# A change to a kernel

A Trainium2 kernel in raw Bass. Each change is traced through the code before it is run; then its result is given, and at the end why.

## The inputs

From the reference program:

~~~python
D_MODEL = 1024
BATCH = 1
SEQ = 512
DEPTH = 2
CHUNK = 64
N_MIXERS = 2
N_CONV_LAYERS = (DEPTH + 1) // 2
N_SSD_LAYERS = DEPTH // 2
N_MOD = 6
EPS = 1e-6
SC_WIDTH = 3
M_EXPAND = 2
M_D_INNER = M_EXPAND * D_MODEL
M_HEAD_DIM = 64
M_N_HEADS = M_D_INNER // M_HEAD_DIM
M_N_GROUPS = 8
M_HEADS_PER_GROUP = M_N_HEADS // M_N_GROUPS
M_D_STATE = 128
M_CONV_WIDTH = 4
M_CONV_DIM = M_D_INNER + 2 * M_N_GROUPS * M_D_STATE
M_IN_DIM = M_D_INNER + M_CONV_DIM + M_N_HEADS
SSD_CHUNK = CHUNK
D_FF = -(-8 * D_MODEL // (3 * 256)) * 256
DEPTH_2 = 1
ATTN_HEAD_DIM = 64
ATTN_WIDTH = D_MODEL // 2
ATTN_HEADS = ATTN_WIDTH // ATTN_HEAD_DIM
LEFT_CHUNKS = 8
BAND = (LEFT_CHUNKS + 1) * CHUNK
REL_CLIP = 128
N_REL = 2 * REL_CLIP + 1
DN_HEAD_DIM = 128
DN_WIDTH = D_MODEL - ATTN_WIDTH
DN_HEADS = DN_WIDTH // DN_HEAD_DIM
CONV_WIDTH = 4
MIX_WIDTH = ATTN_WIDTH + DN_WIDTH
IN_PROJ_WIDTH = 3 * ATTN_WIDTH + 4 * DN_WIDTH + 2 * DN_HEADS
PEER_HEADS = 8
PEER_KEY_DIM = 256
N_KEYS = 128
def setup_inputs(seed=0):
    out = dict(first_inputs(seed))
    for name, value in second_inputs(seed + 1).items():
        if name != "x":
            out[name + "_2"] = value
    return out
def setup_inputs(seed=0):
    import zlib
    import numpy as np
    out = dict(_drawn_inputs(seed))
    spreads = {}
    factors = {'m_conv_b': 5.794,
     'm_d': 3.007,
     'm_norm_g': 21.043,
     'norm1_gain_2': 8.0,
     'attn_q_gain_2': 8.0,
     'attn_k_gain_2': 8.0,
     'attn_out_gain_2': 64.0,
     'dn_a_log_2': 3.987,
     'dn_dt_bias_2': 3.005,
     'dn_out_gain_2': 22.99,
     'norm2_gain_2': 42.302,
     'peer_query_gain_2': 41.256,
     'attn_rel_bias_2': 5.626}
    for name, (base, spread) in spreads.items():
        noise = np.random.default_rng([zlib.crc32(name.encode()), seed]).standard_normal(out[name].shape)
        drawn = base * np.exp(spread * noise) if base else spread * noise
        out[name] = jnp.asarray(drawn.astype(out[name].dtype))
    for name, factor in factors.items():
        out[name] = (out[name] * factor).astype(out[name].dtype)
    return out
~~~

## The kernel

This version passes the check below. Parts that the changes do not touch are left out, as marked.

~~~python
from contextlib import ExitStack
import concourse.bass as bass
from concourse import mybir
ALU = mybir.AluOpType
ACT = mybir.ActivationFunctionType
F32 = mybir.dt.float32
F32R = mybir.dt.float32r
U32 = mybir.dt.uint32
AX_X = mybir.AxisListType.X
D = 1024
S = 512
FF = 2816
# ... lines 13 to 36 left out
    def tick(self, key):
        self.n += 1
        self.value[key] = self.n
        return self.sem, 1
    def at(self, key):
        return self.sem, self.value.get(key, 0)
# ... lines 43 to 48 left out
    def tick(self, key, slot=0):
        self.n[slot] += 16
        self.value[key] = (self.sems[slot], self.n[slot])
        return self.sems[slot], 16
    def at(self, key):
        return self.value.get(key, (self.sems[0], 0))
class Ring:
    def __init__(self, items, book):
        self.items, self.no, self.keys = items, {}, []
        book.append(self)
    def begin(self):
        self.keys = []
    def claim(self, key):
        self.no[key] = len(self.keys)
        self.keys.append(key)
        return self.items[self.no[key] % len(self.items)]
# ... lines 65 to 76 left out
    def claim(self, key, banks):
        i = self.turn.get(banks, 0)
        self.turn[banks] = i + 1
        b = banks[i % len(banks)]
        self.where[key] = (b, self.n[b])
        self.n[b] += 1
        return self.aps[b]
    def __getitem__(self, key):
        return self.aps[self.where.get(key, (0, 0))[0]]
    def vacant(self, key):
        b, n = self.where[key]
        return self.sems[b], n
    def release(self, key):
        return self.sems[self.where.get(key, (0, 0))[0]], 1
    def done(self, key):
        b, n = self.where.get(key, (0, -1))
        return self.sems[b], n + 1
class Unissued:
    def then_inc(self, sem, value):
        return self
class Engine:
    def __init__(self, e):
        self.e, self.known = e, {}
    def wait_ge(self, sem, value):
        if value > self.known.get(sem.name, 0):
            self.known[sem.name] = value
            if self.e is not None:
                self.e.wait_ge(sem, value)
    def mm(self, o, a, b, start=True, stop=True, skip=False):
        if self.e is None:
            return Unissued()
        return self.e.matmul(o, a, b, start=start, stop=stop, skip_group_check=skip)
# ... lines 109 to 112 left out
    def act(self, o, a, func, bias=0.0, scale=1.0, accum=None):
        if self.e is None:
            return Unissued()
        if accum is None:
            return self.e.activation(o, a, func, bias=bias, scale=scale)
        return self.e.activation(o, a, func, bias=bias, scale=scale, accum_out=accum)
    def tt(self, o, a, b, op):
        if self.e is None:
            return Unissued()
        return self.e.tensor_tensor(o, a, b, op)
    def ts(self, o, a, s1, op0, s2=None, op1=None):
        if self.e is None:
            return Unissued()
        if op1 is None:
            return self.e.tensor_scalar(o, a, s1, None, op0)
        return self.e.tensor_scalar(o, a, s1, s2, op0, op1)
    def stt(self, o, a, s, b, op0, op1):
        if self.e is None:
            return Unissued()
        return self.e.scalar_tensor_tensor(out=o, in0=a, scalar=s, in1=b, op0=op0, op1=op1)
# ... lines 133 to 142 left out
    def copy(self, o, a):
        return Unissued() if self.e is None else self.e.tensor_copy(o, a)
    def recip(self, o, a):
        return Unissued() if self.e is None else self.e.reciprocal(o, a)
    def red(self, o, a, op):
        return Unissued() if self.e is None else self.e.tensor_reduce(o, a, AX_X, op)
# ... lines 149 to 157 left out
def drive(*programs):
    live = list(programs)
    while live:
        live = [g for g in live if next(g, True) is None]
def build(nc, t, out):
    ctx = ExitStack()
    with ctx:
        book = []
        new_sem = lambda name: ctx.enter_context(nc.semaphore(name))
        signal = lambda name: Signal(new_sem(name), book)
# ... lines 168 to 170 left out
        psum = ctx.enter_context(nc.psum_tensor("psum", [128, 8, 512], F32))
# ... lines 172 to 176 left out
        at = [0]
# ... lines 178 to 220 left out
        ps = Psum([psum[:, i, :] for i in range(8)], [new_sem(f"bank{i}_free") for i in range(8)], book)
        ga = Psum(tmp[3:6], [new_sem(f"ga{i}_free") for i in range(3)], book)
# ... lines 223 to 498 left out
        at[0] = BASE
# ... lines 500 to 549 left out
        at[0] = BASE
# ... lines 551 to 587 left out
        at[0] = BASE
# ... lines 589 to 641 left out
            def done(ins):
                step[0] += 1
                ins.then_inc(*sig.tick((tag, "soft", step[0])))
                e.wait_ge(*sig.at((tag, "soft", step[0])))
# ... lines 646 to 755 left out
        def dve_ssd_a(e, n):
# ... lines 757 to 764 left out
            e.tt(quads(segb[p]), quads(ps[k2]), cstok[:, c, hs].unsqueeze(2).broadcast_to([128, 4, 128]),
                 ALU.subtract).then_inc(*s_seg.tick(n))
            e.tt(cbm[p], ps[k1][:, 0:128], tri, ALU.mult)
            e.wait_ge(*s_seg.at(n))
            e.ts(segb[p], segb[p], 0.0, ALU.min).then_inc(*s_min.tick(n))
# ... lines 770 to 777 left out
        def act_ssd_a(e, n):
# ... lines 779 to 789 left out
            e.act(btk[p], ps[k1][:, 128:256], ACT.Copy).then_inc(*ps.release(k1))
# ... lines 791 to 825 left out
        def dve_ssd_b(e, n):
# ... lines 827 to 832 left out
            if c == 3:
                e.wait_ge(*s_y.at(n))
                for u in range(2):
                    kk = 2 * g + u
                    e.stt(xs[:, kk, :], xs[:, kk, :], cc("md", kk), ps["sy", g, u], ALU.mult, ALU.add).then_inc(
                        *ps.release(("sy", g, u)))
            elif c:
# ... lines 840 to 844 left out
                e.tt(kept, ps["ss", g, c][:, 0:256], kept, ALU.add).then_inc(*ps.release(("ss", g, c)))
        def act_ssd_b(e, n):
            g, c = ITS[n]
            if c == 0:
                e.wait_ge(*s_st.at(n))
                e.act(st[g % 2], ps["ss", g, 0][:, 0:256], ACT.Copy).then_inc(*ps.release(("ss", g, 0)))
# ... lines 851 to 855 left out
        def act_norm_pair(e, g):
            for u in range(2):
                e.wait_ge(*ga.done(("z", 2 * g + u)))
                act_square(e, ("zn", g, u), xs[:, 2 * g + u, :])
            act_rstd(e, ("zn", g), rst[g % 2])
        def dve_norm_pair(e, g):
            dve_rstd(e, ("zn", g), ("zn", g, 1), 256, rst[g % 2])
            e.wait_ge(*rs_ok.at(("zn", g)))
            for u in range(2):
                kk = 2 * g + u
                e.stt(xs[:, kk, :], xs[:, kk, :], cc("mng", kk), rst[g % 2], ALU.mult, ALU.mult).then_inc(
# ... lines 867 to 875 left out
        def act_z(e, kk):
            act_ahead(e)
            b = ga.claim(("z", kk), (0, 1, 2))
            e.wait_ge(*ga.vacant(("z", kk)))
# ... lines 880 to 883 left out
        def dve_z(e, kk):
            dve_ahead(e)
            e.wait_ge(*ps.done(("z", kk)))
            e.tt(xs[:, kk, :], xs[:, kk, :], ga["z", kk], ALU.mult).then_inc(*ga.release(("z", kk)))
# ... lines 888 to 923 left out
        at[0] = hi_at
        o_f, o_r = [tiles(a, 16) for a in take_r(8192)]
        ol_r = tiles(take_r(8192, xs_at)[1], 16)
        def act_o(e):
            for kk in range(16):
                e.wait_ge(*n_ok.at(kk))
                e.act(o_r[:, kk, :], xs[:, kk, :], ACT.Copy).then_inc(*o_hi.tick(kk))
        def dve_o(e):
            for kk in range(16):
                e.wait_ge(*o_hi.at(kk))
                e.tt(ol_r[:, kk, :], xs[:, kk, :], o_f[:, kk, :], ALU.subtract).then_inc(*o_lo.tick(kk))
        orhs = lambda k: (o_r[:, k, :], ol_r[:, k, :])
        half_of = lambda f: slice(256 * f, 256 * f + 256)
        part = [slice(128 * j, 128 * j + 128) for j in range(4)]
        pairs = lambda a: a.rearrange("p (k n) -> p k n", k=2)
        merge = lambda a: a.rearrange("p k n -> p (k n)")
        v4 = lambda a: a.rearrange("p (h n) -> p h n", h=4)
        bc = lambda a: a.unsqueeze(2).broadcast_to([128, 4, 128])
        each = lambda a: a.unsqueeze(1).broadcast_to([128, 4, 128])
        tail = view("tail", LOW, WORDS - LOW, F32)
        t_at = [0]
        def room(n):
            a = t_at[0]
            t_at[0] += n
            assert t_at[0] <= WORDS - LOW, t_at[0]
# ... lines 949 to 958 left out
        keys = tiles(room(256), 2)
        iota, qrs = room(16), room(32)
        vals = tiles(room(256), 16)
        vidx = tiles(room(256).bitcast(U32), 16)
        vif = tiles(room(256), 16)
        tv = tiles(room(128), 8)
        tpos = tiles(room(128).bitcast(U32), 8)
        tab = room(128).bitcast(U32)
        taf, ea = room(128), room(128)
        sm8 = room(16)
        gates = [room(128) for _ in range(2)]
        eidx = [room(128).bitcast(U32) for _ in range(2)]
        dots = [room(GG) for _ in range(8)]
        halo = tiles(room(36), 12)
        pair_of = lambda a: a.rearrange("p (c h) -> p c h", c=2)
        btok, gtok, eg, eb, wk, gl = [pair_of(room(8)) for _ in range(6)]
# ... lines 975 to 981 stand in the diff
        PT = [tiles(over[:, 7680 + 512 * i:8192 + 512 * i], 4) for i in range(2)]
        Q, K, V, Z = [tiles(over[:, 1024 * i:1024 * i + 1024], 4) for i in range(4)]
        SB = [over[:, 2048:4096], over[:, 0:2048]]
        nine = lambda a: [a[:, 512 * i:512 * i + 512] for i in range(9)]
        kv_mem = tail[:, 3584:7680]
        spare_set = [kv_mem[:, 512 * i:512 * i + 512] for i in range(8)] + [merge(H[:, 4:6, :])]
        first_set = [m[:, 512 * i:512 * i + 512] for m in ring_mem[0:3] for i in range(4)][0:9]
        SETS = [nine(over[:, 4096:8704]), first_set, nine(over[:, 4096:8704]), spare_set]
# ... lines 990 to 995 left out
        HB, AVB, ATB, QGB, SCB, QSB = (2, 3, 4, 5, 6, 7), (2,), (3, 4), (4, 5, 6), (2, 3), (7,)
        PJB = ((0, 1, 5, 6, 7), (5, 6, 7))
        rel_in, lvl_in, key_in = landed("rel_landed"), landed("levels_landed"), landed("keys_landed", 2)
        t_h, q_ok, rel_ok, keys_ok = [
            signal(n) for n in ("h_tail", "qk_normed", "rel_masked", "keys_scaled")]
        s_ok, s_max, s_e, s_nrm, s_t, av_ok, aog_ok = [
            signal(n) for n in ("scores", "score_max", "probs", "probs_normed", "probs_turned", "att_values",
                                "att_normed")]
        ba_act, ba_dve, ba_pe = signal("ba_act"), signal("ba_dve"), signal("ba_pe")
        d_conv, d_silu, d_ok = signal("dn_conv"), signal("dn_silu"), signal("dn_normed")
# ... lines 1006 to 1012 stand in the diff
        def par(*programs):
            live = list(programs)
            while live:
                live = [g for g in live if next(g, True) is None]
                if live:
                    yield
        def wait_steps(n):
            for _ in range(n):
                yield
        def some(steps, n):
            for _ in range(n):
                next(steps, None)
# ... lines 1025 to 1048 left out
        def act_norm(e, i, f):
            for s in range(8):
                for m in ((0, 1), (2,), (3,))[s] if s < 3 else ():
# ... lines 1052 to 1054 left out
                    e.act(pairs(b), xT[:, 2 * m:2 * m + 2, half_of(f)], ACT.Square).then_inc(*sq_ok.tick(("tn", i, f, m)))
# ... lines 1056 to 1061 left out
        def dve_norm(e, i, f):
            for s in range(8):
                if s == 3:
                    dve_rstd(e, ("tn", i, f), ("tn", i, f, 3), D, rst[0][:, 0:256], 256)
                for k in range(4 * (s - 5), 4 * (s - 5) + 4) if s in (5, 6) else ():
# ... lines 1067 to 1071 left out
                    e.stt(hrows(k), xT[:, k, half_of(f)], pre(i, k), rst[0][:, 0:256], ALU.mult, ALU.mult).then_inc(
# ... lines 1073 to 1075 left out
        def pe_qkv(e, f):
            for s in range(15):
# ... lines 1078 to 1094 left out
                elif 8 <= n < 12:
# ... lines 1096 to 1101 left out
                    ins.then_inc(*ga.release(("v", f, n)))
                yield
        def act_qkv(e, f):
            for s in range(15):
                n = s - 1
                if 0 <= n < 12:
                    e.wait_ge(*gemm.at(pc["qkv", f, n]))
                    o = ps["qkv", f, n][:, 0:256]
                    if n < 8:
# ... lines 1111 to 1114 left out
                        e.act(sq[key][:, half_of(n % 2)], o, ACT.Square).then_inc(*sq_ok.tick(("rn", f, n)))
                        e.act(qk_at(n, f), o, ACT.Copy).then_inc(*ps.release(("qkv", f, n)))
                    else:
                        b = ga.claim(("v", f, n), (0, 1, 2))
                        e.wait_ge(*ga.vacant(("v", f, n)))
                        e.act(b[:, 0:256], o, ACT.Copy).then_inc(*ps.release(("qkv", f, n)))
                n = s - 3
                if 8 <= n < 12:
                    m = n - 8
                    e.wait_ge(*ga.done(("v", f, n)))
                    e.act(vtok[:, 2 * f:2 * f + 2, 128 * m:128 * m + 128], pairs(ps["vt", f, n][:, 0:256]),
                          ACT.Copy).then_inc(*ps.release(("vt", f, n)))
# ... lines 1127 to 1189 left out
        def act_att(e, f):
            for s in range(22):
                n = s - 4
                if 0 <= n < 16:
# ... lines 1194 to 1197 left out
                    e.act(PT[n % 2][:, 0:c + 1, :], ps["ap", f, n][:, 0:128 * c + 128].rearrange("p (j n) -> p j n", n=128),
                          ACT.Copy).then_inc(*ps.release(("ap", f, n)))
# ... lines 1200 to 1205 left out
                if n in (7, 15):
                    i = n // 8
                    e.wait_ge(*av_ok.at((f, n)))
                    e.act(qT[:, :, part[i]], v4(ps["av", f, i]), ACT.Copy).then_inc(*ps.release(("av", f, i)))
                yield
        def dve_att(e, f):
            mask_rel(e, f)
            for s in range(22):
                n = s - 2
                if 0 <= n < 16:
# ... lines 1216 to 1219 left out
                    e.ts(b[:, 0:L], b[:, 0:L], s4[:, 3:4], ALU.mult).then_inc(*s_nrm.tick((f, n, 1)))
                n = s - 1
                if 0 <= n < 16:
# ... lines 1223 to 1229 left out
                    if L > 256:
                        e.ts(b[:, 0:L - 256], ps["as", f, n][:, 0:L - 256], 0.125, ALU.mult, T[:, h, 0:1],
                             ALU.add).then_inc(*s_max.tick((f, n, 2)))
                    e.stt(b[:, L - near:L], ps["as", f, n][:, L - near:L], 0.125, T[:, h, 256 - near:256], ALU.mult,
                          ALU.add).then_inc(*ps.release(("as", f, n)))
# ... lines 1235 to 1237 left out
                    e.red(s4[:, 0:1], b[:, 0:L], ALU.max).then_inc(*s_max.tick((f, n, 0)))
                    e.wait_ge(*s_max.at((f, n, 0)))
                    e.ts(s4[:, 1:2], s4[:, 0:1], -1.0, ALU.mult).then_inc(*s_max.tick((f, n, 1)))
# ... lines 1241 to 1248 left out
        def act_aog(e, f):
            for m in range(2):
# ... lines 1251 to 1253 left out
                e.act(b, merge(qT[:, 2 * m:2 * m + 2, :]), ACT.Square).then_inc(*sq_ok.tick(("aog", f, m)))
# ... lines 1255 to 1257 left out
        def dve_aog(e, f):
# ... lines 1259 to 1262 left out
            for k in range(4):
                e.stt(qT[:, k, :], qT[:, k, :], cc("aog", k), rst[0][:, 0:256], ALU.mult, ALU.mult).then_inc(
# ... lines 1265 to 1302 left out
        def act_dnp(e, f):
            for s in range(18):
# ... lines 1305 to 1317 left out
                if s == 5:
                    e.wait_ge(*ba_pe.at((f, "turned")))
                    e.act(flat(btok), ps["bt", f][:, 0:8], ACT.Copy).then_inc(*ps.release(("bt", f)))
                    e.act(flat(gtok), ps["gt", f][:, 0:8], ACT.Copy).then_inc(*ps.release(("gt", f)))
# ... lines 1322 to 1327 left out
                if 0 <= d < 12:
                    key = "dn", f, d
                    b = ga.claim(key, (0, 1, 2))
                    e.wait_ge(*ga.vacant(key))
                    e.wait_ge(*gemm.at(pc[key]))
                    e.act(b[:, 0:256], ps[key][:, 0:256], ACT.Copy).then_inc(*ps.release(key))
                d = s - 3
                if 0 <= d < 12:
                    key = "dn", f, d
                    dst = dn_at(d)
                    e.wait_ge(*ga.done(key))
                    e.act(dst, dst, ACT.Silu).then_inc(*d_silu.tick((f, d)))
                    if d < 8:
# ... lines 1341 to 1345 left out
                        e.act(sq[k2][:, half_of(d % 2)], dst, ACT.Square).then_inc(*sq_ok.tick(("dnn", f, d)))
# ... lines 1347 to 1358 left out
        def dve_dnp(e, f):
            for s in range(18):
                if s == 2:
                    if f == 0:
                        e.wait_ge(*ba_act.at("nega"))
                        e.ts(d_nega[32:36, :], d_nega[32:36, :], -1.0, ALU.mult).then_inc(*ba_dve.tick("nega"))
                    softplus_dve(e, gT, soft, ba_act.at((f, "exp")), ba_dve, f)
                    e.ts(gT, gT, d_nega[32:36, 0:1], ALU.mult).then_inc(*ba_dve.tick((f, "g")))
# ... lines 1367 to 1370 left out
                if 0 <= d < 12:
                    key = "dn", f, d
                    b, y = ga[key], dn_at(d)
                    w = lambda tap: col[:, COL["dcw"] + 12 * tap + d:COL["dcw"] + 12 * tap + d + 1]
                    e.wait_ge(*ps.done(key))
# ... lines 1376 to 1382 stand in the diff
                        if f:
                            e.stt(y[:, 0:n], halo[:, d, 3 - n:3], w(tap), y[:, 0:n], ALU.mult, ALU.add).then_inc(
                                *d_conv.tick((key, tap, "edge")))
                        e.stt(y[:, n:256], b[:, 0:256 - n], w(tap), y[:, n:256], ALU.mult, ALU.add).then_inc(
                            *(d_conv.tick((key, tap)) if tap else ga.release(key)))
# ... lines 1388 to 1393 left out
                if s in (14, 15):
                    for g in (2 * (s - 14), 2 * (s - 14) + 1):
                        e.wait_ge(*rs_ok.at(("dnn", f, g)))
                        x = merge((Q, K)[g // 2][:, 2 * (g % 2):2 * (g % 2) + 2, :])
                        e.stt(x, x, 128.0 ** -0.5 if g < 2 else 1.0, R4[g], ALU.mult, ALU.mult).then_inc(
                            *d_ok.tick((f, g)))
                yield
        own = lambda c: (c // 2, part[c % 2], SETS[c])
# ... lines 1402 to 1404 left out
        def pe_invert(e, c):
            f, cs, (Lt, Xb, Db, dcy, DT, A_, Ktk, Vtk, GB) = own(c)
# ... lines 1407 to 1419 left out
            for h in range(4):
                ins = e.mm(o[:, part[h]], btok[:, j, h:h + 1].broadcast_to([128, 128]), ident)
# ... lines 1422 to 1493 left out
        def dve_invert(e, c):
# ... lines 1495 to 1499 left out
            e.tt(v4(dcy), each(gt_), bc(gtok[:, j, :]), ALU.mult).then_inc(*i_dve.tick((c, "gt")))
# ... lines 1501 to 1507 left out
            e.tt(v4(dcy), v4(dcy), each(tri), ALU.mult).then_inc(*i_dve.tick((c, "decay")))
# ... lines 1509 to 1517 left out
            e.tt(v4(Lt), v4(Lt), each(tris), ALU.mult).then_inc(*i_dve.tick((c, "L")))
# ... lines 1519 to 1522 left out
            e.tt(v4(Xb), v4(ps["lt", c]), each(lvl[:, 0, :]), ALU.mult).then_inc(*ps.release(("lt", c)))
            e.wait_ge(*ps.done(("lt", c)))
            e.tt(v4(Db), each(ident), v4(Xb), ALU.subtract).then_inc(*i_dve.tick((c, "D")))
            yield
            e.wait_ge(*i_pe.at((c, "xt")))
            e.stt(v4(DT), v4(ps["xt", c]), -1.0, each(ident), ALU.mult, ALU.add).then_inc(*ps.release(("xt", c)))
            yield
            for lev in range(1, 7):
                x, k1, k2 = ("x", c, lev), ("d", c, lev), ("dt", c, lev)
                e.wait_ge(*i_pe.at(x))
                e.tt(v4(Xb), v4(ps[x]), each(lvl[:, lev, :]), ALU.mult).then_inc(*ps.release(x))
# ... lines 1534 to 1536 left out
                if lev < 6:
                    e.wait_ge(*d_at(c, lev - 1))
                    e.tt(Db, Db, ps[k1], ALU.subtract).then_inc(*ps.release(k1))
                e.tt(DT, DT, ps[k2], ALU.subtract).then_inc(*ps.release(k2))
# ... lines 1541 to 1579 left out
        def act_advance(e, c):
# ... lines 1581 to 1585 left out
            e.act(Vn, ps["vn", c], ACT.Copy).then_inc(*ps.release(("vn", c)))
            yield
            e.wait_ge(*a_pe.at((c, "o")))
            e.act(mixd[:, :, cs], v4(ps["o", c]), ACT.Copy).then_inc(*ps.release(("o", c)))
            if c == 0:
                e.wait_ge(*a_pe.at((0, "kv")))
                e.act(Sst, ps["kv", 0], ACT.Copy).then_inc(*ps.release(("kv", 0)))
            yield
        def dve_advance(e, c):
            f, cs, (Lt, Xb, Db, dcy, DT, A_, Ktk, Vtk, GB) = own(c)
            j = c % 2
            if c:
# ... lines 1598 to 1602 left out
                e.tt(Rb, Vtk, Rb, ALU.subtract).then_inc(*a_dve.tick((c, "R")))
            yield
            yield
            if c in (1, 2):
# ... lines 1607 to 1611 left out
                e.tt(Sst, ps["kv", c], Sst, ALU.add).then_inc(*ps.release(("kv", c)))
# ... lines 1613 to 1630 left out
        def dve_post(e, f):
# ... lines 1632 to 1637 left out
            for g in range(2):
                e.wait_ge(*rs_ok.at(("dm", f, g)))
                y = merge(mixd[:, 2 * g:2 * g + 2, :])
                e.stt(y, y, cc("dog"), rst[g], ALU.mult, ALU.mult).then_inc(*mix_ok.tick((f, g, 0)))
            yield
            for g in range(2):
                y = merge(mixd[:, 2 * g:2 * g + 2, :])
                e.wait_ge(*mix_ok.at((f, g, 0)))
                e.wait_ge(*ps.done(("dz", f, 3)))
                e.tt(y, y, merge(Z[:, 2 * g:2 * g + 2, :]), ALU.mult).then_inc(*mix_ok.tick((f, g)))
# ... lines 1648 to 1659 left out
        def dve_wo(e, f):
            if f == 0:
                dve_derived_post(e, 4)
            for s in range(9):
                if s:
                    key = "wo", f, s - 1
                    x = xT[:, s - 1, half_of(f)]
# ... lines 1667 to 1669 left out
                    e.stt(x, ps[key][:, 0:256], post(4, s - 1), x, ALU.mult, ALU.add).then_inc(*ps.release(key))
                yield
        def pe_pq(e, f):
            for s in range(20):
                if s < 16:
                    key = "pq", f, s
                    o = ps.claim(key, QGB)
                    e.wait_ge(*ps.vacant(key))
                    pe_plain(e, pc[key], o[:, 0:256], hrows, (lambda k: t_h.at((5, f, k))) if s == 0 else None)
                n = s - 2
                if 0 <= n < 16:
                    if n % 4 == 0:
                        for j in range(2):
                            ps.claim(("sc", 2 * f + j, n // 4), SCB)
                            e.wait_ge(*ps.vacant(("sc", 2 * f + j, n // 4)))
                    e.wait_ge(*keys_ok.at(1))
                    e.wait_ge(*ps.done(("pq", f, n)))
                    for j in range(2):
                        ins = e.mm(ps["sc", 2 * f + j, n // 4][:, part[n % 4]], ga["pq", f, n][:, part[j]], keys[:, n % 2, :])
                    ins.then_inc(*ga.release(("pq", f, n)))
                    if n == 0:
                        ps.claim(("qs", f), QSB)
                        e.wait_ge(*ps.vacant(("qs", f)))
                    if n % 2:
                        b = sq["pq", f, n // 2]
                        e.wait_ge(*sq_ok.at(("pq", f, n)))
# ... lines 1696 to 1699 left out
                        ins.then_inc(*sq.release(("pq", f, n // 2)))
                yield
        def act_pq(e, f):
            for s in range(20):
                n = s - 1
                if 0 <= n < 16:
                    key = "pq", f, n
                    if n % 2 == 0:
                        sq.claim(("pq", f, n // 2), (0, 1, 2))
                        e.wait_ge(*sq.vacant(("pq", f, n // 2)))
                    b = sq["pq", f, n // 2]
                    e.wait_ge(*gemm.at(pc[key]))
                    e.act(b[:, half_of(n % 2)], ps[key][:, 0:256], ACT.Square).then_inc(*sq_ok.tick(key))
                    b = ga.claim(key, (0, 1, 2))
# ... lines 1714 to 1724 stand in the diff
                    e.act(q, q, ACT.Ln).then_inc(*ln_ok.tick(("qs", f)))
                    e.wait_ge(*ln_ok.at(("qs", f)))
                    e.act(q, q, ACT.Exp, scale=-0.5).then_inc(*q_rs.tick(f))
                yield
        def dve_pq(e, f):
            for s in range(20):
                if s == 0 and f == 0:
                    e.wait_ge(*key_in.at("keys"))
                    for u in range(2):
                        e.ts(keys[:, u, :], keys[:, u, :], cc("pqg", u), ALU.mult).then_inc(*keys_ok.tick(u))
                if s == 18:
                    e.wait_ge(*sq.done(("pq", f, 7)))
                    e.ts(qrs[:, 16 * f:16 * f + 16], ps["qs", f][:, 0:16], 1.0 / 256, ALU.mult, EPS,
                         ALU.add).then_inc(*ps.release(("qs", f)))
                yield
# ... lines 1740 to 1750 left out
        def act_tok(e, c):
            yield
            for u in range(2):
# ... lines 1754 to 1756 left out
                e.act(htk[c % 2][:, 512 * u:512 * u + 512], ps["htk", c, u], ACT.Copy).then_inc(*ps.release(("htk", c, u)))
                yield
        def dve_top16(e, c, name, a, s, v, x):
            e.vmax(v[:, 0:8], s).then_inc(*k_dve.tick((c, name, a, 0)))
            e.wait_ge(*k_dve.at((c, name, a, 0)))
            e.vindex(x[:, 0:8], v[:, 0:8], s).then_inc(*k_dve.tick((c, name, a, 1)))
            e.wait_ge(*k_dve.at((c, name, a, 1)))
            e.vdrop(s, v[:, 0:8], s).then_inc(*k_dve.tick((c, name, a, 2)))
            e.wait_ge(*k_dve.at((c, name, a, 2)))
            e.vmax(v[:, 8:16], s).then_inc(*k_dve.tick((c, name, a, 3)))
# ... lines 1767 to 1833 stand in the diff
            e.recip(sm8[:, 8:16], sm8[:, 0:8]).then_inc(*k_dve.tick((c, "gate_rec")))
# ... lines 1835 to 1840 stand in the diff
            yield from par(pe_att(e, f), both(wait_steps(16 * f), pe_dnp(e, f)))
            yield from par(pe_invert(e, 2 * f), pe_invert(e, 2 * f + 1), pe_aog(e, f))
            yield from pe_advance(e, 2 * f)
            yield from pe_advance(e, 2 * f + 1)
# ... lines 1845 to 1847 left out
            yield from par(pe_pq(e, f), both(pe_tok(e, 2 * f), pe_tok(e, 1) if f == 0 else wait_steps(3)))
        def act_main(e, f, ranks=iter(())):
            yield from act_norm(e, 4, f)
            load_rel(e, f)
            if f == 0:
                e.dma(merge(lvl), t["levels"]).then_inc(*lvl_in.tick(0))
                e.dma(merge(keys), t["keys"]).then_inc(*key_in.tick("keys", 0))
                e.dma(iota, t["iota"]).then_inc(*key_in.tick("iota", 1))
            yield from act_qkv(e, f)
            yield from par(act_att(e, f), both(wait_steps(16 * f), act_dnp(e, f)))
            yield from par(act_invert(e, 2 * f), act_invert(e, 2 * f + 1), act_aog(e, f))
            yield from act_advance(e, 2 * f)
            yield from act_advance(e, 2 * f + 1)
            yield from act_post(e, f)
# ... lines 1862 to 1868 stand in the diff
            yield from dve_norm(e, 4, f)
            yield from dve_qkv(e, f)
            yield from par(dve_att(e, f), both(wait_steps(16 * f), dve_dnp(e, f)))
            yield from par(dve_invert(e, 2 * f), dve_invert(e, 2 * f + 1), dve_aog(e, f))
            yield from dve_advance(e, 2 * f)
            yield from dve_advance(e, 2 * f + 1)
            yield from dve_post(e, f)
            yield from dve_wo(e, f)
            if f == 0:
# ... lines 1878 to 1887 stand in the diff
            yield from b
        GROUPS = 128 // GG
        more = [over[:, 2048:4096], over[:, 4096:6144], over[:, 6144:8192], kv_mem[:, 0:2048], kv_mem[:, 2048:4096]]
        SLOTS = ring_mem + more
        slot_no = [n % NRING if n < 256 else (n - 256 + 256 % NRING) % len(SLOTS) for n in range(512)]
        last_use, prev = {}, []
        for n in range(512):
            prev.append(last_use.get(slot_no[n]))
            last_use[slot_no[n]] = n
        g_in = landed("expert_landed", len(SLOTS))
        g_own = signal("expert_added_own")
# ... lines 1899 to 1901 left out
        by_pe = [n for n in range(512) if not own_add(n)]
        turn = {n: i for i, n in enumerate(by_pe)}
        added = lambda n: g_own.at(n) if own_add(n) else g_mm.at(n)
        stored = landed("stored", 2)
# ... lines 1906 to 1912 stand in the diff
                    *g_in.tick((c, i), slot_no[n]))
        def dve_dots(e, c, grp):
            n = 128 * c + GG * grp
            d = dots[(n // GG) % 8]
# ... lines 1917 to 1919 left out
            for i in range(GG):
                s = SLOTS[slot_no[n + i]]
                e.wait_ge(*g_in.at((c, GG * grp + i)))
                e.ttr(s[:, 0:1024], s[:, 0:1024], htk[c % 2], d[:, i:i + 1]).then_inc(*g_dot.tick(n + i))
        def dve_gate(e, c, grp):
            n = 128 * c + GG * grp
            d = dots[(n // GG) % 8]
            e.wait_ge(*g_gelu.at(n))
            e.wait_ge(*gate_ok.at(c))
            e.tt(d, d, gates[c % 2][:, GG * grp:GG * grp + GG], ALU.mult).then_inc(*g_act.tick((c, grp)))
        def act_gelu(e, c, grp):
            n = 128 * c + GG * grp
# ... lines 1932 to 1934 left out
        def act_diag(e, c, grp):
            n = 128 * c + GG * grp
            d = dots[(n // GG) % 8]
            e.wait_ge(*g_act.at((c, grp)))
            for i in range(GG):
# ... lines 1940 to 1944 left out
                e.act(diag[k % 8], ident, ACT.Copy, scale=d[:, i:i + 1]).then_inc(*g_diag.tick(n + i))
        def pe_add(e, c, grp):
            for i in range(GG):
                s_i = GG * grp + i
# ... lines 1949 to 1955 left out
                e.wait_ge(*g_in.at((c, s_i)))
# ... lines 1957 to 1961 left out
        def pe_finish(e, c):
            for u in range(2):
# ... lines 1964 to 1966 left out
                for k in range(4):
                    ins = e.mm(o[:, part[k]], post(5, 4 * u + k).broadcast_to([128, 128]), ident)
# ... lines 1969 to 1974 left out
        def dve_add(e, c, grp):
            for i in range(GG):
                n = 128 * c + GG * grp + i
                if not own_add(n):
                    continue
                v, g = SLOTS[slot_no[n]][:, 1024:2048], dots[(n // GG) % 8][:, i:i + 1]
                e.wait_ge(*g_act.at((c, grp)))
                before = [m for m in range(128 * c, n) if own_add(m)]
                if before:
                    e.wait_ge(*g_own.at(before[-1]))
                    e.stt(fin_out, v, g, fin_out, ALU.mult, ALU.add).then_inc(*g_own.tick(n))
                else:
                    for u in range(2):
                        e.wait_ge(*stored.at((c - 1, u)))
                    e.ts(fin_out, v, g, ALU.mult).then_inc(*g_own.tick(n))
        def dve_finish(e, c):
            e.wait_ge(*g_mm.at(128 * c + 127))
            e.wait_ge(*g_own.at(max(n for n in range(128 * c, 128 * c + 128) if own_add(n))))
            for u in range(2):
                f = fin_out[:, 512 * u:512 * u + 512]
                e.tt(f, ps["acc", c, u], f, ALU.add).then_inc(*ps.release(("acc", c, u)))
# ... lines 1996 to 2000 left out
            for u in range(2):
# ... lines 2002 to 2004 left out
                e.tt(f, ps["xo", c, u], f, ALU.add).then_inc(*ps.release(("xo", c, u)))
        def store(e, c):
            for u in range(2):
# ... lines 2008 to 2014 stand in the diff
                if i < EARLY:
# ... lines 2016 to 2022 stand in the diff
        def pe_experts(e):
            main = pe_main(e, 1)
# ... lines 2025 to 2031 stand in the diff
                    next(late, None)
                if g:
                    pe_add(e, *ALL_GROUPS[g - 1])
                if g and grp == 0:
                    pe_finish(e, c - 1)
            pe_add(e, *ALL_GROUPS[-1])
            pe_finish(e, 3)
        def act_experts(e):
            ranked = [act_topk(e, c) for c in range(4)]
            main = act_main(e, 1, ranked[2])
            before_rows(main, iter(()))
            drive(ranked[0])
            for g, (c, grp) in enumerate(ALL_GROUPS):
                if grp == 0:
                    ranks = iter(()) if c == 3 else ranked[c + 1]
                    late = act_tok(e, 3) if c == 2 else iter(())
                act_gelu(e, c, grp)
                if g:
                    act_diag(e, *ALL_GROUPS[g - 1])
                if c and grp == 8:
                    store(e, c - 1)
                if grp % 2:
                    steps_of(c, grp // 2, main, ranks)
                    next(late, None)
            act_diag(e, *ALL_GROUPS[-1])
        def dve_experts(e, ranks):
            ranked = [ranks] + [dve_topk(e, c) for c in range(1, 4)]
            main = dve_main(e, 1, ranked[2])
            before_rows(main, ranks)
            drive(ranks)
            for g, (c, grp) in enumerate(ALL_GROUPS):
                if grp == 0:
                    ranks = iter(()) if c == 3 else ranked[c + 1]
                    late = wait_steps(3) if c == 2 else iter(())
                dve_dots(e, c, grp)
                if g:
                    dve_gate(e, *ALL_GROUPS[g - 1])
                    dve_add(e, *ALL_GROUPS[g - 1])
                if c and grp == 1:
                    dve_finish(e, c - 1)
                if grp % 2:
                    steps_of(c, grp // 2, main, ranks)
                    next(late, None)
# ... lines 2075 to 2084 left out
        def pe_program(e):
# ... lines 2086 to 2089 left out
            pe_out(e, 0, GROUP, lambda k: (u_r[:, k, :], ul_r[:, k, :]), lambda k: ga.done(("cu", k)))
# ... lines 2091 to 2101 left out
            drive(pe_main(e, 0))
            pe_experts(e)
        def act_program(e):
# ... lines 2105 to 2120 left out
            act_xbc(e)
            act_ssd(e)
            act_o(e)
            act_out(e, 2, MGROUPS)
            act_pre(e, 3)
            act_ffn(e, 3)
            act_out(e, 3, FGROUPS)
            drive(act_main(e, 0))
            act_experts(e)
        def dve_program(e):
            while nxt["dve"] < 16:
                dve_ada(e, nxt["dve"], raw_first[nxt["dve"] % 8])
                nxt["dve"] += 1
            for j in range(4):
                dve_fin(e, j)
            dve_derived(e, 0)
# ... lines 2137 to 2156 left out
            ranks = dve_topk(e, 0)
            drive(dve_main(e, 0, ranks))
            dve_experts(e, ranks)
# ... lines 2160 to 2278 left out
~~~

## The check

Each version is built for the chip and then run in the instruction-level simulator with its race detector on. The run must end, and the outputs must be finite and agree with the reference within bounds. A version can fail by a data race, a semaphore race, a deadlock, NaN or inf, wrong values, a read of memory that it has not written, or a refusal by the build. The simulator fills memory that was never written with NaN and refuses most reads of bytes that still belong to an earlier tile.

## Change 1, to the kernel above

~~~diff
--- before.py
+++ after.py
@@ -975,7 +975,6 @@
         d_nega = room(1)
         sm = [room(4) for _ in range(4)]
         NRING = (WORDS - LOW - t_at[0]) // 2048
-        RING = t_at[0]
         ring_mem = [room(2048) for _ in range(NRING)]
         T = tiles(over[:, 4096:6144], 8)
         Sb = [over[:, 6144 + 512 * i:6656 + 512 * i] for i in range(3)]
@@ -1006,7 +1005,8 @@
         turned, i_pe, i_dve = signal("kv_turned"), signal("inv_products"), signal("inv_masked")
         a_pe, a_dve, mix_ok = signal("adv_products"), signal("adv_updated"), signal("dn_mix")
         sc_pe, q_rs = signal("key_scores"), signal("query_rstd")
-        k_dve, k_gate, idx_ok, gate_ok = [signal(n) for n in ("ranked", "gate_exp", "experts_found", "gates")]
+        k_dve, k_gate, idx_ok, gate_ok, sc_ok = [
+            signal(n) for n in ("ranked", "gate_exp", "experts_found", "gates", "scores_in")]
         tk_pe, f_pe, f_g, f_add = [signal(n) for n in ("turned_h", "turned_x", "gate_row", "out_added")]
         g_dot, g_gelu, g_act, g_diag, g_mm = [
             signal(n) for n in ("dots", "gelu", "gated", "diag", "expert_added")]
@@ -1376,7 +1376,7 @@
                     if f == 0:
                         e.copy(halo[:, d, :], b[:, 253:256]).then_inc(*d_conv.tick((key, "halo")))
                     else:
-                        e.wait_ge(*idx_ok.at(1))
+                        e.wait_ge(*idx_ok.at((1, 3)))
                     e.ts(y, b[:, 0:256], w(3), ALU.mult).then_inc(*d_conv.tick((key, 3)))
                     for tap, n in ((2, 1), (1, 2), (0, 3)):
                         e.wait_ge(*d_conv.at((key, tap + 1)))
@@ -1714,11 +1714,12 @@
                     e.wait_ge(*ga.vacant(key))
                     e.act(b[:, 0:256], ps[key][:, 0:256], ACT.Copy).then_inc(*ps.release(key))
                 n = s - 3
-                if 0 <= n < 16 and n % 4 == 3:
+                if 0 <= n < 16 and n % 2:
                     e.wait_ge(*ga.done(("pq", f, n)))
                     for j in range(2):
-                        key = "sc", 2 * f + j, n // 4
-                        e.act(SB[j][:, 512 * (n // 4):512 * (n // 4) + 512], ps[key], ACT.Copy).then_inc(*ps.release(key))
+                        key, half = ("sc", 2 * f + j, n // 4), half_of(n % 4 // 2)
+                        e.act(SB[j][:, 128 * n - 128:128 * n + 128], ps[key][:, half], ACT.Copy).then_inc(
+                            *(ps.release(key) if n % 4 == 3 else sc_ok.tick((2 * f + j, n // 4))))
                 if s == 19:
                     e.wait_ge(*ps.done(("qs", f)))
                     q = qrs[:, 16 * f:16 * f + 16]
@@ -1767,67 +1768,39 @@
             e.wait_ge(*k_dve.at((c, name, a, 3)))
             e.vindex(x[:, 8:16], v[:, 8:16], s).then_inc(*k_dve.tick((c, name, a)))
         def act_topk(e, c):
-            yield from wait_steps(31)
+            yield from wait_steps(32)
             e.wait_ge(*k_dve.at((c, "gate_in")))
             e.act(gates[c % 2], gates[c % 2], ACT.Exp).then_inc(*k_gate.tick(c))
             yield
         def dve_topk(e, c):
             f, j = c // 2, c % 2
             Sc, cand = tiles(SB[j], 16), tiles(SB[j], 8)
-            for a in range(16):
-                e.wait_ge(*ps.done(("sc", c, a // 4)))
-                dve_top16(e, c, "ranked", a, Sc[:, a, :], vals[:, a, :], vidx[:, a, :])
-                yield
-            e.wait_ge(*k_dve.at((c, "ranked", 15)))
-            e.copy(merge(vif), merge(vidx)).then_inc(*k_dve.tick((c, "vif")))
-            e.wait_ge(*q_rs.at(f))
-            v8 = vals.rearrange("p (h two) n -> p h (two n)", two=2)
-            e.tt(v8, v8, qrs[:, 16 * f + 8 * j:16 * f + 8 * j + 8].unsqueeze(2).broadcast_to([128, 8, 32]),
-                 ALU.mult).then_inc(*k_dve.tick((c, "scaled")))
-            e.wait_ge(*k_dve.at((c, "scaled")))
             va = vals.rearrange("p (h two) n -> p h two n", two=2)
             ia = vif.rearrange("p (h two) n -> p h two n", two=2)
-            e.tt(cand.rearrange("p h (a b) -> p h a b", a=16), va[:, :, 0, :].unsqueeze(3).broadcast_to([128, 8, 16, 16]),
-                 va[:, :, 1, :].unsqueeze(2).broadcast_to([128, 8, 16, 16]), ALU.add).then_inc(*k_dve.tick((c, "cand")))
-            e.wait_ge(*k_dve.at((c, "cand")))
-            yield
-            for h in range(8):
-                dve_top16(e, c, "best", h, cand[:, h, :], tv[:, h, :], tpos[:, h, :])
-                yield
-            e.wait_ge(*k_dve.at((c, "best", 7)))
-            posf = merge(tpos)
-            e3 = SB[j].rearrange("p (k a) -> p k a", a=16)
-            e4 = SB[j].rearrange("p (h k a) -> p h k a", h=8, k=16)
-            iob = iota.unsqueeze(1).broadcast_to([128, 128, 16])
-            e.wait_ge(*key_in.at("iota"))
-            for u in range(2):
-                if u:
-                    e.ts(tab, posf, 15, ALU.bitwise_and).then_inc(*k_dve.tick((c, "tab", u)))
-                else:
-                    e.ts(tab, posf, 4, ALU.logical_shift_right).then_inc(*k_dve.tick((c, "tab", u)))
-                e.wait_ge(*k_dve.at((c, "tab", u)))
-                e.copy(taf, tab).then_inc(*k_dve.tick((c, "taf", u)))
-                e.wait_ge(*k_dve.at((c, "taf", u)))
-                e.tt(e3, taf.unsqueeze(2).broadcast_to([128, 128, 16]), iob, ALU.is_equal).then_inc(
-                    *k_dve.tick((c, "eq", u)))
-                e.wait_ge(*k_dve.at((c, "eq", u)))
-                yield
-                e.tt(e4, e4, ia[:, :, u, :].unsqueeze(2).broadcast_to([128, 8, 16, 16]), ALU.mult).then_inc(
-                    *k_dve.tick((c, "pick", u)))
-                e.wait_ge(*k_dve.at((c, "pick", u)))
-                yield
-                e.red(taf if u else ea, e3, ALU.add).then_inc(*k_dve.tick((c, "sum", u)))
-                e.wait_ge(*k_dve.at((c, "sum", u)))
-                yield
-            e.stt(ea, ea, 128.0, taf, ALU.mult, ALU.add).then_inc(*k_dve.tick((c, "ea")))
-            e.wait_ge(*k_dve.at((c, "ea")))
-            if c > 1:
-                e.wait_ge(*g_in.at((c - 2, 127)))
-            e.copy(eidx[c % 2], ea).then_inc(*idx_ok.tick(c))
+            for q in range(4):
+                for h in (2 * q, 2 * q + 1):
+                    e.wait_ge(*(ps.done(("sc", c, q)) if h % 2 else sc_ok.at((c, q))))
+                    for a in (2 * h, 2 * h + 1):
+                        dve_top16(e, c, "ranked", a, Sc[:, a, :], vals[:, a, :], vidx[:, a, :])
+                        yield
+                    e.wait_ge(*k_dve.at((c, "ranked", 2 * h + 1)))
+                    e.tt(cand[:, h, :].rearrange("p (a b) -> p a b", a=16), va[:, h, 0, :].unsqueeze(2).broadcast_to([128, 16, 16]),
+                         va[:, h, 1, :].unsqueeze(1).broadcast_to([128, 16, 16]), ALU.add).then_inc(*k_dve.tick((c, "cand", h)))
+                    e.wait_ge(*k_dve.at((c, "cand", h)))
+                    dve_top16(e, c, "best", h, cand[:, h, :], tv[:, h, :], tpos[:, h, :])
+                    yield
+                dve_found(e, c, q, 0, ia)
+                yield
+                dve_found(e, c, q, 1, ia)
+                yield
             g3 = gates[c % 2].rearrange("p (h n) -> p h n", h=8)
             if c > 1:
                 e.wait_ge(*g_act.at((c - 2, GROUPS - 1)))
-            e.tt(g3, tv, tv[:, :, 0:1].broadcast_to([128, 8, 16]), ALU.subtract).then_inc(*k_dve.tick((c, "gate_in")))
+            e.tt(g3, tv, tv[:, :, 0:1].broadcast_to([128, 8, 16]), ALU.subtract).then_inc(*k_dve.tick((c, "above")))
+            e.wait_ge(*q_rs.at(f))
+            e.wait_ge(*k_dve.at((c, "above")))
+            e.tt(g3, g3, qrs[:, 16 * f + 8 * j:16 * f + 8 * j + 8].unsqueeze(2).broadcast_to([128, 8, 16]),
+                 ALU.mult).then_inc(*k_dve.tick((c, "gate_in")))
             e.wait_ge(*k_gate.at(c))
             e.red(sm8[:, 0:8], g3, ALU.add).then_inc(*k_dve.tick((c, "gate_sum")))
             e.wait_ge(*k_dve.at((c, "gate_sum")))
@@ -1835,6 +1808,38 @@
             e.wait_ge(*k_dve.at((c, "gate_rec")))
             e.tt(g3, g3, sm8[:, 8:16].unsqueeze(2).broadcast_to([128, 8, 16]), ALU.mult).then_inc(*gate_ok.tick(c))
             yield
+        def dve_found(e, c, q, u, ia):
+            own = slice(32 * q, 32 * q + 32)
+            pos = merge(tpos)[:, own]
+            scores = SB[c % 2][:, 512 * q:512 * q + 512]
+            e3 = scores.rearrange("p (k a) -> p k a", a=16)
+            e4 = scores.rearrange("p (h k a) -> p h k a", h=2, k=16)
+            if u == 0:
+                e.wait_ge(*k_dve.at((c, "ranked", 4 * q + 3)))
+                e.copy(merge(vif[:, 4 * q:4 * q + 4, :]), merge(vidx[:, 4 * q:4 * q + 4, :])).then_inc(*k_dve.tick((c, "vif", q)))
+                e.wait_ge(*k_dve.at((c, "vif", q)))
+                e.wait_ge(*k_dve.at((c, "best", 2 * q + 1)))
+                e.ts(tab[:, own], pos, 4, ALU.logical_shift_right).then_inc(*k_dve.tick((c, "tab", q, u)))
+            else:
+                e.ts(tab[:, own], pos, 15, ALU.bitwise_and).then_inc(*k_dve.tick((c, "tab", q, u)))
+            e.wait_ge(*k_dve.at((c, "tab", q, u)))
+            e.copy(taf[:, own], tab[:, own]).then_inc(*k_dve.tick((c, "taf", q, u)))
+            e.wait_ge(*k_dve.at((c, "taf", q, u)))
+            e.wait_ge(*key_in.at("iota"))
+            e.tt(e3, taf[:, own].unsqueeze(2).broadcast_to([128, 32, 16]), iota.unsqueeze(1).broadcast_to([128, 32, 16]),
+                 ALU.is_equal).then_inc(*k_dve.tick((c, "eq", q, u)))
+            e.wait_ge(*k_dve.at((c, "eq", q, u)))
+            e.tt(e4, e4, ia[:, 2 * q:2 * q + 2, u, :].unsqueeze(2).broadcast_to([128, 2, 16, 16]), ALU.mult).then_inc(
+                *k_dve.tick((c, "pick", q, u)))
+            e.wait_ge(*k_dve.at((c, "pick", q, u)))
+            e.red((taf if u else ea)[:, own], e3, ALU.add).then_inc(*k_dve.tick((c, "sum", q, u)))
+            e.wait_ge(*k_dve.at((c, "sum", q, u)))
+            if u:
+                e.stt(ea[:, own], ea[:, own], 128.0, taf[:, own], ALU.mult, ALU.add).then_inc(*k_dve.tick((c, "ea", q)))
+                e.wait_ge(*k_dve.at((c, "ea", q)))
+                if c > 1:
+                    e.wait_ge(*g_in.at((c - 2, 127)))
+                e.copy(eidx[c % 2][:, own], ea[:, own]).then_inc(*idx_ok.tick((c, q)))
         def pe_main(e, f):
             yield from pe_norm(e, 4, f)
             yield from pe_qkv(e, f)
@@ -1862,7 +1867,7 @@
             yield from wait_steps(9)
             yield from act_norm(e, 5, f)
             yield from par(act_pq(e, f), both(act_tok(e, 2 * f), act_tok(e, 1) if f == 0 else wait_steps(3)),
-                           both(wait_steps(6), first(ranks, 14)))
+                           both(wait_steps(RANK_AT), first(ranks, 14, 2)))
         def dve_main(e, f, ranks=iter(())):
             if f == 0:
                 dve_derived(e, 4)
@@ -1878,10 +1883,11 @@
                 dve_derived(e, 5)
                 dve_derived_post(e, 5)
             yield from dve_norm(e, 5, f)
-            yield from par(dve_pq(e, f), both(wait_steps(6), first(ranks, 14)))
-        def first(steps, n):
+            yield from par(dve_pq(e, f), both(wait_steps(RANK_AT), first(ranks, 14, 2)))
+        RANK_AT = 6
+        def first(steps, n, each):
             for _ in range(n):
-                next(steps, None)
+                some(steps, each)
                 yield
         def both(a, b):
             yield from a
@@ -1906,7 +1912,9 @@
         def pool_gather(e):
             for n in range(512):
                 c, i = n // 128, n % 128
-                e.wait_ge(*idx_ok.at(c))
+                e.wait_ge(*idx_ok.at((c, i // 32)))
+                if c == 2 and slot_no[n] >= NRING:
+                    e.wait_ge(*idx_ok.at((2, 3)))
                 if prev[n] is not None:
                     e.wait_ge(*added(prev[n]))
                 e.gather(SLOTS[slot_no[n]], t["experts"], eidx[c % 2][:, i:i + 1]).then_inc(
@@ -2008,7 +2016,7 @@
                 e.wait_ge(*ps.done(("xo", c, u)))
                 e.dma(out[0, 128 * c:128 * c + 128, 512 * u:512 * u + 512], fin_out[:, 512 * u:512 * u + 512]).then_inc(
                     *stored.tick((c, u), u))
-        EARLY, LEFT = 18, 18
+        EARLY, LEFT = 12, 12
         def before_rows(main, ranks):
             for i in range(LEFT):
                 some(ranks, 1)
@@ -2016,7 +2024,7 @@
                     some(main, 1)
         def steps_of(c, grp, main, ranks):
             if c < 2 and next(main, True) is None:
-                some(ranks, 2 if c == 0 else 0)
+                some(ranks, 1 + grp % 2 if c == 0 else 0)
             else:
                 some(ranks, 2 if c == 1 else 1)
         ALL_GROUPS = [(c, grp) for c in range(4) for grp in range(GROUPS)]
@@ -2025,7 +2033,7 @@
             before_rows(main, iter(()))
             for g, (c, grp) in enumerate(ALL_GROUPS):
                 if grp == 0:
-                    ranks = iter(()) if c == 3 else wait_steps(32)
+                    ranks = iter(()) if c == 3 else wait_steps(33)
                     late = pe_tok(e, 3) if c == 2 else iter(())
                 if grp % 2:
                     steps_of(c, grp // 2, main, ranks)
~~~

### Trace

1. Hunks in order.
 - `RING` is dropped.
 - Signal `sc_ok` is added.
 - The `dve_dnp` wait becomes `idx_ok.at((1, 3))`.
 - `act_pq` copies the key scores in half banks (banks 2 and 3, `SCB`) into `SB[j]`.
 - `act_topk` waits 32 steps. `dve_topk` is regrouped by quarters, with `cand` per head, the query scale moved to the gates, and a new `dve_found` writing `eidx` 32 columns at a time.
 - `first` takes two ranking steps per call, and `RANK_AT` is 6.
 - `pool_gather` waits per quarter, plus `(2, 3)` for slots from `NRING` up.
 - `EARLY` and `LEFT` become 12. `steps_of` gives 1 or 2 ranking steps when `c == 0`. PE's `wait_steps` becomes 33.

2. `RING`: no printed line reads it. Lines left out might; nothing printed decides this.

3. Indices of the half copies.
 - n=1: PSUM columns `half_of(0)` = 0:256, destination 0:256.
 - n=3: `half_of(1)` = 256:512, destination 256:512.
 - n=9: PSUM half 0, destination 1024:1280.
 - n=15: half 1, destination 1792:2048.
 PE writes `part[n % 4]`, so half 0 holds n=4q and 4q+1. `ga.done(("pq", f, n))` proves both, since PE finishes matmuls in order. The bank is still released once, at n=4q+3. `sc_ok` is incremented only by ACT, in issue order, so its waits have one meaning.

4. Order of the first half copy against PE. Is bank 2 still being written while ACT reads it? ACT reads half 0 of q=0 in its step s=4. PE then issues `e.mm(ps["sc", 2 * f + j, n // 4][:, part[n % 4]], ...)` for n=2 into the same bank, columns 256:384. Its waits there are `ps.done(("pq", f, 2))` and `keys_ok`. The release of pq 2 is ACT's copy at s=3, before the read at s=4. The bank vacancy wait is made only at `n % 4 == 0`. The pq gemm that PE runs first, number 4, needs bank vacancies given by ACT copies that precede the read at s=4.

5. The other possible closers are `sc_ok` and the square ring. PE never waits on `sc_ok`. `sq_ok.at(("pq", f, n))` for n=1 precedes the read too. So no printed wait puts PE's n=2 matmul after ACT's half read. The same holds at n=5 against 6, n=9 against 10 and n=13 against 14, in banks 2 and 3. The bytes are disjoint, but the bank and the quadrants are the same. The Trainium skill's PSUM page says a TensorE write and a ScalarE read on one bank × quadrant collide even at disjoint columns, and that the guard must be by bank. The old code read only after n=4q+3 and had no such overlap.

6. DVE ranking arithmetic. Head h occupies columns 256h of `SB[j]`: `Sc` tiles 2h and 2h+1, and `cand` tile h. `cand` is written after the wait on `ranked 2h+1`, so both score tiles are finished. `found` for q=0 covers 0:512, after `best 1`; q=3 covers 1536:2048. `tpos` columns 32q:32q+32 are heads 2q and 2q+1. `ia[:, 2q:2q+2, u, :]` matches `e4` at [128,2,16,16]. The sums are ordered by waits, and `taf` is reused only after `eq`. The rstd factor is positive, so it keeps the ordering, and the gates take it before Exp. These values agree.

7. Step counts. Each quarter yields 3+3+2 = 8, so `idx_ok((c, 3))` comes in next 32 and the gate in next 33, which matches ACT's `wait_steps(32)`. In `dve_pq`, next 1 falls at step 6 and needs ACT s=4. Next 4 at step 7 needs s=6; next 9 at step 10 needs s=8; next 25 at step 18 needs s=16; next 28 at step 19 needs s=18. ACT at s=19 waits on `qs`, issued by DVE at s=18 ahead of next 25. No cycle.

8. Does `dve_dnp` wait on its own future? `f == 1` waits `idx_ok((1, 3))` on the same queue. Norm takes 8 and qkv about 15, then 16 waiting steps, so the first conv lies near main step 40 or later. `EARLY` gives 12; ranking runs 1, 2, 1, 2, and reaches 31 after 21 calls and 33 after 22, at main step 34. It is ahead, provided c=0 has at least 22 calls. The printed main parts already add up to about 100 steps, and main runs only for c < 2, so GROUPS must be large and this closes.

9. End of main. Before: 18 early calls, with 18 ranking steps left needing 9 calls. Now: 12 early calls, with 33 − 28 = 5 left needing 3. Both leave the same allowance for main, so c=2 still finishes ranking in time.

10. The new early wait `g_in.at((0, 127))`, at next 8 of c=2, comes at pq step 9, about 90 or more main steps in. By then DVE is in c=1 and its dots have already consumed row 127. No self-wait.

11. Gathers. Row i reads column i, in quarter i//32, written before `idx_ok((c, i//32))`. c=0 gathers may begin during f=0 pq; ring memory also serves `first_set`, whose chunk-1 users precede `wo`. For c=2, `more[0]` is `SB[0]`; the added wait on `(2, 3)` holds those slots until the scores are consumed. c=3 ranks in over 0:2048, which is no slot. Closed.

12. Weighing. Ranking, slots, indices and step counts hold as far as printed. The one open access pair is PE's write of column part 2 against ACT's read of half 0 in banks 2 and 3. It lacks an ordering wait on every schedule, though the two need not meet in time. If the detector judges by bank, it should report this first; if only by bytes or actual overlap, the version can pass. The forecast is a PSUM bank conflict, with moderate confidence.

Verdict before the run: it fails with a data race (chance of passing: 50 in 100).

### Result

The version failed with a data race.

~~~text
PsumBankConflict: PSUM bank conflict (core 0): PE WRITE(psum) and the earlier Activation READ(psum) both use PSUM bank 3, partitions 0-31, and nothing orders them: the earlier instruction is Activation instruction #916 and engine PE is only synchronized with Activation instructions through #913.
Prior Instruction I-13567 : ACT Activation wait:S[ga0_free]>=40 out=[dt.float32@tail_61_set+9728:[[37256, 128], [1, 256]]] in=[dt.float32@psum_set+1536:[[4096, 128], [1, 256]], 0, 1, 0] func=ActivationFunctionType.Copy  update:S[scores_in]++1
Current Instruction I-8154 :  PE Matmult out=[dt.float32@psum_set+1792:[[4096, 128], [1, 128]]] in=[dt.float32@tail_61_set+20352:[[37256, 128], [1, 128]], dt.float32@arena_set+11845:[[15944, 128], [1, 128]]] start_tensor_calc=True stop_tensor_calc=True tile_size=(128, 128) tile_position=(0, 0) 
~~~

## Trying a fix

Steps 4 and 5 found this. The Activation read at 1536 (3 × 512, 256 wide, `scores_in`) is a half-0 copy from bank 3; PE's write at 1792, 128 wide, is `part[2]`, n=4q+2. PE must wait for `sc_ok` there.

~~~diff
--- before.py
+++ after.py
@@ -1685,4 +1685,6 @@
                     e.wait_ge(*keys_ok.at(1))
                     e.wait_ge(*ps.done(("pq", f, n)))
+                    if n % 4 == 2:
+                        e.wait_ge(*sc_ok.at((2 * f + 1, n // 4)))
                     for j in range(2):
                         ins = e.mm(ps["sc", 2 * f + j, n // 4][:, part[n % 4]], ga["pq", f, n][:, part[j]], keys[:, n % 2, :])
~~~

ACT ticks `sc_ok` for j=0 before j=1, so one wait covers banks 2 and 3 in every quarter. PE at s=n+2 waits for ACT at s=n+2, which needs pq matmul n-1 and gemm n+1, both from PE's step n+1. The bank vacancy at `n % 4 == 0` already has that lag, so no cycle shows. The main risk is a second fault hidden behind this one, in the regrouped ranking or the earlier gathers. Chance of passing: 80 in 100.

The patched version deadlocked.

~~~text
DeadlockException: Deadlock detected!
simulate(): machine quiescent with 51 timeline(s) still parked — deadlock:
  core 0 I-13667: parked on SemWait { wait: SyncWait { sync_type: semaphore, id: 135, ant_name: Some("scaled"), wait_mode: sem_ge_imm, wait_value: Some(81), wait_reg: None }, receive_overhead_ns: 8 }
  core 0 I-13669: parked on DeviceAcquire { device: Engine { engine: Activation, component: WAIT_STAGE }, role: OTHER, parts: DeviceParts { mask: 65535, mode: 0 } }
  core 0 I-13671: parked on DeviceAcquire { device: Engine { engine: Activation, component: WAIT_STAGE }, role: OTHER, parts: DeviceParts { mask: 65535, mode: 0 } }
  core 0 I-13673: parked on DeviceAcquire { device: Engine { engine: Activation, component: WAIT_STAGE }, role: OTHER, parts: DeviceParts { mask: 65535, mode: 0 } }
[cut]
~~~

### A second try, on top of the first

The bank conflict is gone; a hidden fault shows. Instruction 13667, held at Activation's wait stage, needs `scaled` at 81, likely a scale for an `act_rstd` in `act_main(e, 1)`; the message is cut before any DVE line can be identified. `first(ranks, 14, 2)` takes 28 of the 33 steps of chunk 0. In `before_rows` DVE therefore reaches the gate step at i=4 and waits for `k_gate`. ACT issues that Exp in `drive(ranked[0])`, after twelve main steps, which need DVE's later main steps: `dve_norm` writes its rows at s 5 and 6. The old code, with 14 of 32 steps done, met the gate only at i=17. The gate must follow all early main steps; DVE's own `drive(ranks)` stands there. Three ranking steps beforehand leave margin.

~~~diff
--- before.py
+++ after.py
@@ -2022,5 +2022,5 @@
         def before_rows(main, ranks):
             for i in range(LEFT):
-                some(ranks, 1)
+                some(ranks, 1 if i < 3 else 0)
                 if i < EARLY:
                     some(main, 1)
~~~

DVE now issues its twelve main steps after 31 ranking steps; steps 32 and 33 follow in `drive(ranks)`, as ACT's Exp does. ACT and PE pass an empty iterator there, so their order is unchanged, and `EARLY` keeps main's allowance. Later chunks give DVE and ACT equal ranking steps, main first. The risks are a fault further on in the gathers or slots, or another wait behind `scaled` in left-out lines. Chance of passing: 68 in 100.

The patched version passed the check.

The last run confirms that both faults are cured; the patched version was not run on a chip. The first hunk was run without the second and deadlocked; the second was not run without the first. Ranking step 32 needlessly follows main's early steps, since only step 33 waits for ACT's Exp. "The gate must follow all early main steps" is too strong: it must only not block work that ACT's Exp needs. Main's steps do not all come "after 31 ranking steps": the first two follow 29 and 30. Linking `scaled` to `act_rstd` was a guess at left-out lines, and for `act_norm` it does not fit the printed order: `dve_rstd` at s = 3 is main step 4, issued before the gate at i = 4. The message does not show what the parked wait needs, so the cycle is inferred: ACT's early steps reach `act_qkv`, whose products, made in lines partly left out, should need the rows that DVE writes at s 5 and 6, behind the gate. The last run bears this out, because the second hunk moves only ranking steps 32 and 33, and of these only step 33 waits for work that ACT had still to issue.

## Why change 1 failed

The Trainium skill's PSUM page says that a TensorE write and a ScalarE read on one bank × quadrant collide even at disjoint columns, with wrong read data, so an actual overlap could give wrong scores on a chip (not run). Before the change, ACT read a bank only after its last score matmul, and PE's vacancy wait held back the next group.

The second fault is a cycle of program order. An engine may not wait for another engine's instruction while it still holds back, later in its own queue, work that the instruction's queue needs first. DVE ranks inside `before_rows`, while ACT ranks only after it. Before the change, the gate fell in the last pass of that loop, when DVE had issued nearly all the early main steps. Two ranking steps per call of `first` moved the gate to the fifth pass, ahead of eight of the twelve.

The trace in hindsight. The forecast of a data race was right, and steps 4 and 5 decided it. Two claims in step 12 are false. PE's part 2 write is not the one open access pair: for f = 0 the part 3 write (n = 7, 11, 15) was open too, because ACT issues its copy of pq n, which `ps.done(("pq", f, n))` waits for, just before the half read in the same step. The wait before part 2 covers both by PE's queue order. Nor do the step counts hold as an assurance: the numbers are right, but the gate's place among the early steps closes a cycle, and the second run deadlocked. Step 9 counted the 5 ranking steps left for c = 2 but did not place chunk 0's gate among the early steps of `before_rows`, where ACT does not rank. Other recounts hold: 8 yields per quarter, `idx_ok((c, 3))` in next 32, gates in next 33, and 31 and 33 ranking steps after 21 and 22 calls. The first result settles step 12's doubt: the detector judges by bank. Step 2's doubt about `RING` is settled too, since the version built. Step 8 rested on left-out stage lengths and an inferred `GROUPS`; step 10's claim that DVE is already in c = 1 also depends on `GG`, which is not printed. Step 11's claim about users of `first_set` leans partly on left-out lines; the patched version's pass raised nothing against these.

To carry over. When a change makes an engine read part of a PSUM bank earlier, check that every matmul into the same bank and quadrants is ordered before or after the read; disjoint columns do not help, because the conflict is per bank and quadrant. When a change moves a wait earlier in an engine's program, check that neither the awaited instruction nor anything ahead of it in its own queue needs work which the waiting engine issues later.
